# A change to a kernel

A Trainium2 kernel in raw Bass. Each change is traced through the code before it is run; then its result is given, and at the end why.

## The inputs

From the reference program:

~~~python
D_MODEL = 1024
BATCH = 1
SEQ = 512
DEPTH = 2
HEAD_DIM = 64
ROPE_THETA = 10000.0
NORM_EPS = 1e-6
BLOCK = 128
A_HEADS = 6
IDX_HEADS = 8
IDX_DIM = 64
TOPK_MAX = 256
B_GROUPS = ((128, 1), (512, 4), (2048, 16))
B_HEADS_PER_GROUP = 4
B_HEADS = B_HEADS_PER_GROUP * len(B_GROUPS)
C_HEADS = 8
C_KV_HEADS = 2
C_WINDOW = 128
N_BRANCHES = 3
D_FF = 4 * D_MODEL
IN_WIDTHS = (A_HEADS * HEAD_DIM, HEAD_DIM, HEAD_DIM,
             IDX_HEADS * IDX_DIM, IDX_DIM, IDX_HEADS,
             B_HEADS * HEAD_DIM, B_HEADS * HEAD_DIM, B_HEADS * HEAD_DIM,
             C_HEADS * HEAD_DIM, C_KV_HEADS * HEAD_DIM, C_KV_HEADS * HEAD_DIM,
             N_BRANCHES * D_MODEL)
IN_WIDTH = sum(IN_WIDTHS)
CTX_LEN = 256
GRID_W = 64
FOURIER_WIDTH = D_MODEL // 4
N_FOURIER_HEADS = 4
FOURIER_HEAD_DIM = FOURIER_WIDTH // N_FOURIER_HEADS
V_HEAD_DIM = 64
QK_NOPE_DIM = 64
QK_ROPE_DIM = 32
QK_HEAD_DIM = QK_NOPE_DIM + QK_ROPE_DIM
MLA_WIDTH = N_MLA_HEADS * V_HEAD_DIM
N_MOD = 6
def setup_inputs(seed=0):
    out = dict(first_inputs(seed))
    for name, value in second_inputs(seed + 1).items():
        if name != "x":
            out[name + "_2"] = value
    return out
def setup_inputs(seed=0):
    import zlib
    import numpy as np
    out = dict(_drawn_inputs(seed))
    spreads = {}
    factors = {'idx_k_norm': 3.43,
     'sinks': 8.0,
     'ctx_2': 3.958,
     'g_mix_2': 8.0,
     'b_fourier_2': 8.0,
     'g_q_a_2': 8.0,
     'g_kv_a_2': 8.0,
     'g_ffn_2': 6.681,
     'b_dw_2': 6.765,
     'g_final_2': 2.822}
    for name, (base, spread) in spreads.items():
        noise = np.random.default_rng([zlib.crc32(name.encode()), seed]).standard_normal(out[name].shape)
        drawn = base * np.exp(spread * noise) if base else spread * noise
        out[name] = __import__('jax').numpy.asarray(drawn.astype(out[name].dtype))
    for name, factor in factors.items():
        out[name] = (out[name] * factor).astype(out[name].dtype)
    return out
~~~

## The kernel

This version passes the check below. Parts that the changes do not touch are left out, as marked.

~~~python
from contextlib import ExitStack
import numpy as np
import concourse.bass as bass
from concourse import mybir
P = 128
F32 = mybir.dt.float32
F32R = mybir.dt.float32r
I32 = mybir.dt.int32
ACT = mybir.ActivationFunctionType
ALU = mybir.AluOpType
AX = mybir.AxisListType
D = 1024
KT = D // P
T = 512
QB = T // P
DEPTH = 2
HD = 64
# ... lines 18 to 22 left out
TWO_PI = 2.0 * np.pi
ROUND = 1.5 * 2.0 ** 23
A_HEADS, IDX_HEADS, B_HPG, C_HEADS = 6, 8, 4, 8
# ... lines 26 to 32 left out
COL_CK = COL_CQ + C_HEADS * HD
# ... lines 34 to 42 left out
IT_A = IT_IDX + (QB - 1) * IDX_HEADS
IT_B = IT_A + QB * A_HEADS
IT_C = IT_B + QB * B_HPG
ITEMS1 = IT_C + QB * C_HEADS
SX_A, SX_B, SX_C, SOFTS1 = 0, QB * A_HEADS, QB * (A_HEADS + B_HPG), QB * (A_HEADS + B_HPG + C_HEADS)
GROUPS1 = 3 * QB
NORMS1 = 2
# ... lines 50 to 55 left out
def shape_constants():
    q = np.arange(P)[:, None]
    s = np.arange(P)[None, :]
    ok = lambda m: np.where(m, 0.0, NEG).astype(np.float32)
    causal = ok(s <= q)
    free = np.zeros((P, 3 * P), np.float32)
# ... lines 62 to 65 left out
    masks = np.concatenate(parts, axis=1)
    half = HD // 2
    inv = (np.float32(10000.0) ** (-np.arange(half, dtype=np.float32) / np.float32(half))).astype(np.float32)
    inv = np.tile(inv, 4)[:, None]
# ... lines 70 to 76 stand in the diff
HG = 4
FQ, FKV = 384, 128
FF2 = 2816
SM = QH ** -0.5
# ... lines 81 to 86 left out
def tiles2(l):
# ... lines 88 to 90 left out
    for c, (_, pairs, _) in enumerate(FFN_CHUNKS):
# ... lines 92 to 104 left out
def win_steps(l):
# ... lines 106 to 108 left out
    for side, n, c0 in pieces(l, True):
        out.append(("norm", f"mix{l}{side}", KT, n, c0))
# ... lines 111 to 116 left out
    for side, n, c0 in pieces(l):
        out.append(("norm", f"q{l}{side}", 3, n, c0))
# ... lines 119 to 122 left out
    for side, n, c0 in pieces(l, True):
        out.append(("norm", f"kv{l}{side}", 1, n, c0))
# ... lines 125 to 137 left out
def norms2():
    k, n, out = (DEPTH * NORMS1 + 1) * KT, DEPTH * NORMS1 + 1, {}
# ... lines 140 to 165 left out
def shape_constants_2():
    n_freq = RH // 4
    inv = (np.float32(10000.0) ** (-np.arange(n_freq, dtype=np.float32) / np.float32(n_freq))).astype(np.float32)
    t = np.arange(T)
    rows, cols = (t // 64).astype(np.float32), (t % 64).astype(np.float32)
    ang = np.concatenate([rows[:, None] * inv, cols[:, None] * inv], axis=1).astype(np.float32)
    cos, sin = np.cos(ang.astype(np.float64)).T, np.sin(ang.astype(np.float64)).T
    table = np.zeros((P, T))
    table[64:96] = np.concatenate([cos, cos])
    table[96:128] = np.concatenate([-sin, sin])
    table = table.astype(np.float32)
    ropes = np.stack([table * np.float32(SM), table], axis=1)
    def dft(n, reps=1):
        a = 2.0 * np.pi * ((np.arange(n)[:, None] * np.arange(n)[None, :]) % n) / n
# ... lines 180 to 182 left out
    chan = np.concatenate([two(c64), two(s64)], axis=1).astype(np.float32)
    pos = []
    for n in (T, TC):
        c, s_ = dft(n)
        scale = 1.0 / np.sqrt(n * 64.0)
        both = np.stack([c * scale, -s_ * scale], axis=1)
        pos.append(both.reshape(n // P, P, 2, n).transpose(1, 0, 2, 3).reshape(P, -1).astype(np.float32))
    return {"c_ropes": ropes.reshape(P, 2 * T), "c_dft": np.concatenate([chan, *pos], axis=1)}
class Names:
    pass
def place(nc, at, name, shape, dt=F32):
    return nc.alloc_sbuf_tensor_at(name, shape, dt, offset=at), (at + 4 * int(np.prod(shape[1:])) + 31) // 32 * 32
def slab_of(c, l=0, per_layer=0, i=0, step=0):
    return l * per_layer + c + i * step, c % 2, l * (per_layer // 2) + c // 2 + i * (step // 2)
def two_stacks(nc, io, out):
    m, s = Names(), Names()
    with ExitStack() as ctx:
        at = 16512
        m.hT, at = place(nc, at, "hT", [P, KT, T])
        m.wst, at = place(nc, at, "wst", [P, 2, SLAB])
        m.whi, at = place(nc, at, "whi", [P, 2, SLAB], F32R)
# ... lines 204 to 213 stand in the diff
        m.sinT, at = place(nc, at, "sinT", [P, T])
        m.masks, at = place(nc, at, "masks", [P, MASKS])
        a_area = at
        m.AQ, at = place(nc, at, "AQ", [P, 3, T])
        m.AK, at = place(nc, at, "AK", [P, T])
        m.IQ, at = place(nc, at, "IQ", [P, 4, T])
        m.IK, at = place(nc, at, "IK", [P, T])
        m.VA, at = place(nc, at, "VA", [P, QB, HD])
        m.IW, at = place(nc, at, "IW", [P, QB, IDX_HEADS])
        m.CQ, at = place(nc, at, "CQ", [P, 4, T])
        m.CK, at = place(nc, at, "CK", [P, T])
        m.VC, at = place(nc, at, "VC", [P, QB, 2 * HD])
        ma_area = at
        m.MA, at = place(nc, at, "MA", [P, 1152])
        m.ikraw, _ = place(nc, ma_area, "ikraw", [P, T])
        m.iknorm, _ = place(nc, ma_area + 2048, "iknorm", [P, T])
        m.OB, _ = place(nc, ma_area, "OB", [P, QB, 4 * HD])
        m.OC, _ = place(nc, a_area, "OC", [P, QB, 8 * HD])
        m.OA, _ = place(nc, a_area + 8192, "OA", [P, QB, 6 * HD])
        m.mh, _ = place(nc, a_area, "mh", [P, KT, T], F32R)
        m.ml, _ = place(nc, a_area + 16384, "ml", [P, KT, T], F32R)
        b_area = at
        assert a_area + 32768 <= b_area
        m.BQK, at = place(nc, at, "BQK", [P, 12, T])
        m.VB, at = place(nc, at, "VB", [P, QB, 12 * HD])
        m.oh, _ = place(nc, b_area, "oh", [P, 9, T], F32R)
        m.ol, _ = place(nc, b_area + 18432, "ol", [P, 9, T], F32R)
# ... lines 241 to 256 stand in the diff
        m.rows, _ = place(nc, work + 4096, "rows", [P, 2, 256])
        m.sg, _ = place(nc, work, "sg", [P, 6, T])
        m.mt, _ = place(nc, work + 12288, "mt", [P, 2, T])
        m.mtmp, _ = place(nc, work + 16384, "mtmp", [P, T])
        m.ur, _ = place(nc, work, "ur", [P, 2, T])
        m.us, _ = place(nc, work + 4096, "us", [P, 2, T])
        m.of, _ = place(nc, work + 8192, "of", [P, 2, T])
        m.sq, _ = place(nc, work + 10368, "sq", [P, 2, T])
        m.vT, _ = place(nc, work + 10368, "vT", [P, 2, T])
        m.cosR, _ = place(nc, work + 14464, "cosR", [P, T])
        m.sinR, _ = place(nc, work + 16512, "sinR", [P, T])
        m.rik, _ = place(nc, work + 18560, "rik", [P, T])
        m.posi, _ = place(nc, work, "posi", [P, T], I32)
# ... lines 270 to 275 stand in the diff
        m.sm2, at = place(nc, at, "sm2", [P, SMALL2])
        m.mod, at = place(nc, at, "mod", [P, 6, KT, 2])
        m.G, at = place(nc, at, "G", [P, 2, KT, 2])
        m.ropes, at = place(nc, at, "ropes", [P, 2, T])
        base2 = at
        m.fT, at = place(nc, at, "fT", [P, 2, TA])
        o_area = at
        m.O2, at = place(nc, at, "O2", [P, 6, KH * VH])
        m.cqr, _ = place(nc, o_area, "cqr", [P, 3, TA])
        m.ckvr, _ = place(nc, o_area + 9216, "ckvr", [P, TA])
        m.krr, _ = place(nc, o_area + 12288, "krr", [P, 2, TA])
        m.f2h, _ = place(nc, o_area, "f2h", [P, 2, TA], F32R)
        m.f2l, _ = place(nc, o_area + 6144, "f2l", [P, 2, TA], F32R)
        c_area = at
        m.cqh, at = place(nc, at, "cqh", [P, 3, TA], F32R)
        m.cql, at = place(nc, at, "cql", [P, 3, TA], F32R)
        m.ckvh, at = place(nc, at, "ckvh", [P, TA], F32R)
        m.ckvl, at = place(nc, at, "ckvl", [P, TA], F32R)
        m.dft, _ = place(nc, c_area, "dft", [P, 2 * P + QB * 2 * T + 2 * 2 * TC])
        w2_area = at
        m.P2, at = place(nc, at, "P2", [P, 2, TA])
        m.PT2, at = place(nc, at, "PT2", [P, 2, TA])
        m.qs2, at = place(nc, at, "qs2", [P, 2, P])
        m.rt, at = place(nc, at, "rt", [P, 2, T])
        m.den2, at = place(nc, at, "den2", [P, 2, HG])
        m.rden2, at = place(nc, at, "rden2", [P, HG])
        m.nmax2, at = place(nc, at, "nmax2", [P, 2])
        assert at <= 229344, at
        m.AB, _ = place(nc, w2_area, "AB", [P, QB, 2, 2 * P])
        m.f2, _ = place(nc, w2_area + 8192, "f2", [P, 2, T])
        x_area = 16512 + 4 * (KT * T + 6 * SLAB)
        m.Q4, _ = place(nc, x_area, "Q4", [P, HG, TA])
        m.K4, _ = place(nc, x_area + 12288, "K4", [P, HG, TA])
        m.V4, _ = place(nc, x_area + 24576, "V4", [P, 6, HG * VH])
        m.gh, at = place(nc, base2, "gh", [P, KT, TA], F32R)
        m.gl, at = place(nc, at, "gl", [P, KT, TA], F32R)
        m.cg, at = place(nc, at, "cg", [P, T])
        m.cv, at = place(nc, at, "cv", [P, T])
        m.sgl, at = place(nc, at, "sgl", [P, T])
        m.gu, at = place(nc, at, "gu", [P, T])
        m.ot2, at = place(nc, at, "ot2", [P, 2, T])
        assert at <= 229344, at
        n_area = w2_area
        m.sq2, _ = place(nc, n_area, "sq2", [P, 2, T])
        m.sum2, _ = place(nc, n_area + 12288, "sum2", [P, TA])
        m.xn2, _ = place(nc, n_area + 4096, "xn2", [P, 2, T])
        m.rstd2, _ = place(nc, n_area + 8192, "rstd2", [P, T])
        psum = ctx.enter_context(nc.psum_tensor("psum", [P, 8 * 512], F32))
        ps = [psum[:, 512 * b:512 * (b + 1)] for b in range(8)]
        ident, ones = m.cst[:, 0:P], m.cst[:, P:2 * P]
        inv, sign = m.cst[:, 256:257], m.cst[:, 257:258]
        def sem(name):
            return ctx.enter_context(nc.semaphore(name))
        s.consts_in, s.pos_in = sem("consts_in"), sem("pos_in")
# ... lines 330 to 342 left out
        s.ik_sq, s.ik_stat = sem("ik_sq"), sem("ik_stat")
        s.ik_var, s.ik_std = sem("ik_var"), sem("ik_std")
# ... lines 345 to 350 left out
        s.o_ready = sem("o_ready")
        s.ot_done, s.of_ready = sem("ot_done"), sem("of_ready")
        s.oh_ready, s.ol_ready = sem("oh_ready"), sem("ol_ready")
# ... lines 354 to 362 stand in the diff
        s.r_ready, s.r_used = sem("r_ready"), sem("r_used")
        s.h_squared = sem("h_squared")
        s.sm2_in, s.ctx_in = sem("sm2_in"), sem("ctx_in")
# ... lines 366 to 390 left out
        @block.sync
        def _(sp):
            sp.dma_start(m.sm1[:, :], io["small_1"]).then_inc(s.gain_in, 16)
# ... lines 394 to 402 stand in the diff
                    sp.wait_ge(s.hi_ready, 2 * i + slot + 1)
                    sp.wait_ge(s.lo_ready, 2 * i + slot + 1)
                    sp.dma_start(m.wst[:, slot, :],
                                 io["weights"][bass.ds(2 * i + slot, 1)].rearrange("a p n -> p (a n)")
                                 ).then_inc(s.loaded[slot], 16)
            sp.wait_ge(s.final_ready, 1)
            sp.dma_start(out, m.hT[:, :, :]).then_inc(s.out_done, 16)
            sp.wait_ge(s.out_done, 16)
        @block.gpsimd
        def _(pool):
            def stage(item, parity, g, tile_ap, row0, qb):
                if g == 0:
                    pool.wait_ge(s.s_done, item + 1)
                return nc.gpsimd.tensor_copy(
                    m.qs[row0:row0 + HD, parity, g, :],
# ... lines 418 to 423 stand in the diff
                item0 = l * ITEMS1
                hold(pool, s.rope_done, l * ROPES1 + ROPES1 + 2)
                for qb in range(1, QB):
                    with pool.Fori(0, IDX_HEADS // 2) as i:
                        for par in range(2):
                            item = item0 + IT_IDX + (qb - 1) * IDX_HEADS + 2 * i + par
                            stage(item, par, 0, pick(m.IQ, i), par * HD, qb).then_inc(s.q_staged, 1)
                for qb in range(QB):
                    with pool.Fori(0, A_HEADS // 2) as i:
                        for par in range(2):
                            item = item0 + IT_A + qb * A_HEADS + 2 * i + par
                            stage(item, par, 0, pick(m.AQ, i), par * HD, qb).then_inc(s.q_staged, 1)
                for qb in range(QB):
                    with pool.Fori(0, B_HPG // 2) as i:
                        for par in range(2):
                            item = item0 + IT_B + qb * B_HPG + 2 * i + par
                            for g in range(3):
                                last = stage(item, par, g, pick(m.BQK, 2 * g + i), par * HD, qb)
                            last.then_inc(s.q_staged, 1)
                for qb in range(QB):
                    with pool.Fori(0, C_HEADS // 2) as i:
                        for par in range(2):
                            item = item0 + IT_C + qb * C_HEADS + 2 * i + par
                            stage(item, par, 0, pick(m.CQ, i), par * HD, qb).then_inc(s.q_staged, 1)
            for l in range(DEPTH):
                with pool.Fori(0, 3) as hg:
                    hold(pool, s.acc_free, tiles2(l)["hg"] - FREE_OFF + (24 if l == 0 else 20) * (hg + 1) + 4)
                    for n, (qb, j, side) in enumerate(items2(l)):
# ... lines 452 to 456 left out
        def _(pe):
# ... lines 458 to 460 left out
            def columns_tile(bank, slot, kts, col, rh, rl, k0=0, late=()):
                for n, k in enumerate(kts):
# ... lines 463 to 482 left out
            def norm_sums(norm):
                hold(pe, s.sq_ready, (norm + 1) * KT)
                pe.matmul(ps[4][:, :], ones, m.sq[:, 1, :], start=True, stop=True).then_inc(s.sq_used, KT)
            class Group:
                def __init__(self, branch, qb, l):
                    first_item, first_soft, heads = ((IT_A, SX_A, A_HEADS), (IT_B, SX_B, B_HPG),
                                                     (IT_C, SX_C, C_HEADS))[branch]
# ... lines 490 to 502 left out
                def turn(self, i, par):
# ... lines 504 to 509 left out
                    for b, c in enumerate(blocks):
                        last = pe.transpose(ps[bank + b // 4][:, (b % 4) * P:(b % 4 + 1) * P],
                                            m.S[:, par, c:c + P], ident)
                    last.then_inc(s.t_done, 1)
                def weighted(self, i, par):
# ... lines 515 to 519 left out
                    for b, v in enumerate(vs):
# ... lines 521 to 551 left out
            for l in range(DEPTH):
# ... lines 553 to 557 left out
                v = FR_A
                for sl in range(5):
                    slab_split(slab0 + SL_A + sl)
                    for t in range(1 if sl == 4 else 2):
# ... lines 562 to 568 stand in the diff
                        v += 1
                bank_free(v)
                hold(pe, s.vt_ready, 2 * l + 1)
                for j in range(2):
                    for b in range(QB):
                        c = (QB * j + b) * HD
                        last = pe.transpose(ps[v % 4][:, c:c + HD], m.vT[HD:P, j, b * P:(b + 1) * P],
                                            m.cst[HD:P, HD:P])
# ... lines 577 to 585 left out
                pe.matmul(ps[4][0:HD, :], m.cst[0:HD, P:P + HD], m.iknorm[0:HD, :], start=True, stop=True
                          ).then_inc(s.ik_stat, 1)
                pe.wait_ge(s.rstd_ready, l + 1)
                for b in range(QB):
                    last = pe.matmul(ps[5][:, b:b + 1], m.rstd[:, b * P:(b + 1) * P], m.cst[:, 0:1],
# ... lines 591 to 615 left out
                for b in range(QB):
                    last = pe.transpose(ps[v % 4][:, b * P:(b + 1) * P], m.vT[:, 0, b * P:(b + 1) * P], ident)
# ... lines 618 to 625 left out
                            pe.wait_ge(s.r_ready, l * IT_A + IT_IDX + (qb - 1) * IDX_HEADS + 2 * i + par + 1)
                            n = (qb + 1) * P
                            pe.matmul(ps[par][:, 0:n], m.qs[:, par, 0, :], m.IK[:, 0:n], start=True, stop=True
                                      ).then_inc(s.s_done, 1)
# ... lines 630 to 643 stand in the diff
                rows_of(0, 0)
                with pe.Fori(0, ADA_SLABS // 2 - 1) as i:
                    rows_of(i, 1)
                    columns_of(i, 0)
# ... lines 648 to 655 left out
                for n, g in enumerate(groups):
# ... lines 657 to 680 left out
                for j in range(9):
                    src, c = (m.OA, j) if j < 3 else (m.OB, j - 3) if j < 5 else (m.OC, j - 5)
                    pe.wait_ge(s.of_ready, l * 9 + j + 1)
                    for b in range(QB):
                        last = pe.transpose(ps[4 + j % 2][:, b * P:(b + 1) * P], src[:, b, c * P:(c + 1) * P], ident)
                    last.then_inc(s.ot_done, 1)
                hold(pe, s.of_ready, (l + 1) * 9 + 2)
                with pe.Fori(0, 2) as jp:
                    for half in range(2):
# ... lines 690 to 699 left out
                        for b, (kts, k0) in enumerate((((0, 1, 2), 0), ((3, 4), 0), ((0, 1, 2, 3), 5))):
# ... lines 701 to 716 left out
                def up(q, i):
                    for sl in range(2):
                        slab_split(slab0 + SL_MLP + 8 * q + 2 * i + sl)
                        for t in range(2):
                            first = isinstance(q, int) and q == i == sl == t == 0
                            late = [(k, s.x_ready, (l * NORMS1 + 1) * KT + k + 1) for k in range(KT)] if first else ()
# ... lines 723 to 725 left out
                            if first:
                                norm_sums(l * NORMS1 + 1)
# ... lines 728 to 763 left out
            def sums2(name, kt, n):
                k0 = NORMS2[name][0]
                if summed(name):
                    c0 = T if name[-1] == "1" else 0
                    pe.wait_ge(s.sq_ready, k0 + kt)
                    pe.matmul(ps[4][:, 0:n], ones, m.sum2[:, c0:c0 + n], start=True, stop=True).then_inc(s.sq_used, kt)
# ... lines 770 to 780 left out
            for l in range(DEPTH):
# ... lines 782 to 923 left out
                for c, (_, pairs, first) in enumerate(FFN_CHUNKS):
# ... lines 925 to 955 left out
        def _(act):
            def split(slab, slot, turn, tiles):
# ... lines 958 to 960 left out
                act.activation(m.whi[:, slot, :], m.wst[:, slot, :], ACT.Copy).then_inc(s.hi_ready, 1)
            def swap_halves(rope, tile_count, src, rows=P):
# ... lines 963 to 965 left out
                for a in range(0, rows, 64):
                    act.activation(m.xs[a:a + 32, rope[1], :], src[a + 32:a + 64, :], ACT.Copy)
                    last = act.activation(m.xs[a + 32:a + 64, rope[1], :], src[a:a + 32, :], ACT.Copy)
                last.then_inc(s.swap_ready, 1)
            def norm(n):
                act.wait_ge(s.var_ready, n + 1)
                act.activation(m.rstd[:, :], m.rstd[:, :], ACT.Sqrt).then_inc(s.std_ready, 1)
            def head(k, gain):
                act.activation(m.xh[:, k, :], m.hT[:, k, :], ACT.Copy, scale=m.sm1[:, gain + k:gain + k + 1]
                               ).then_inc(s.xh_ready, 1)
            def exponentials(group, i, par):
# ... lines 977 to 980 left out
                act.activation(m.S[:, par, 0:width], m.S[:, par, 0:width], ACT.Exp, bias=m.nmax[:, par:par + 1],
                               scale=-1.0, accum_out=m.den[:, (branch * QB + qb) % 2, bass.ds(col, 1)]
                               ).then_inc(s.exp_ready, 1)
            def copies(group, i, par):
# ... lines 985 to 990 left out
                for b in range(0, nb, 4):
                    w = min(4, nb - b) * P
                    last = act.activation(m.PT[:, par, b * P:b * P + w], ps[bank + b // 4][:, 0:w], ACT.Copy)
                last.then_inc(s.t_copied, 1)
            def soft_of(branch, qb):
# ... lines 996 to 1000 left out
                return SX_C + qb * C_HEADS, near + 1, near // P
# ... lines 1002 to 1012 left out
                if k % 2 == 0:
                    act.wait_ge(s.h_in[k // 2], 16)
                head(k, 0)
# ... lines 1016 to 1022 stand in the diff
            act.wait_ge(s.angles, 2)
            act.activation(m.sinT[:, :], m.ang[:, :], ACT.Sin).then_inc(s.tables, 1)
            for l in range(DEPTH):
# ... lines 1026 to 1037 stand in the diff
                        for t in range(2):
                            j = 2 * sl + t
                            swap_halves((rope0 + RP_B + 4 * i + j, (RP_B + j) % 2), tile0 + TL_B + 4 * i + j + 1,
                                        ps[(FR_B + j) % 4])
                        next_split(SL_B + sl, TL_B + 2 * sl + 2 + 4 * i, i, 2)
                act.wait_ge(s.ik_var, l + 1)
                act.activation(m.rik[0:HD, :], m.rik[0:HD, :], ACT.Sqrt).then_inc(s.ik_std, 1)
# ... lines 1045 to 1054 left out
                for qb in range(1, QB):
                    with act.Fori(0, IDX_HEADS // 2) as i:
                        for par in range(2):
# ... lines 1058 to 1061 left out
                            act.activation(m.R[:, par, 0:n], ps[par][:, 0:n], ACT.Relu, scale=float(HD ** -0.5)
                                           ).then_inc(s.r_ready, 1)
                with act.Fori(0, ADA_SLABS // 2) as i:
                    for slot in range(2):
# ... lines 1066 to 1072 stand in the diff
                group_l = lambda soft: l * SOFTS1 + soft
                groups = [(branch, qb) for branch in range(3) for qb in range(QB)]
                pairs_of = lambda group: (A_HEADS, B_HPG, C_HEADS)[group[0]] // 2
                for n, g in enumerate(groups):
# ... lines 1077 to 1088 left out
                for j in range(9):
                    act.wait_ge(s.ot_done, l * 9 + j + 1)
                    act.wait_ge(s.ol_ready, l * 9 + j - 1) if j >= 2 else None
                    act.activation(m.of[:, j % 2, :], ps[4 + j % 2][:, :], ACT.Copy).then_inc(s.of_ready, 1)
                    act.drain()
                    act.activation(m.oh[:, j, :], m.of[:, j % 2, :], ACT.Copy).then_inc(s.oh_ready, 1)
                with act.Fori(0, 2) as jp:
                    for half in range(2):
# ... lines 1097 to 1106 left out
                        for t in range(2):
                            act.wait_ge(s.mt_ready, l * 8 + 4 * jp + 2 * half + t + 2)
                            act.activation(m.mh[:, bass.ds(4 * jp + 2 * half + t, 1), :].rearrange("p a n -> p (a n)"),
                                           m.mt[:, t, :], ACT.Copy).then_inc(s.mh_ready, 1)
# ... lines 1111 to 1116 left out
                norm(l * NORMS1 + 1)
# ... lines 1118 to 1134 left out
            norm(DEPTH * NORMS1)
# ... lines 1136 to 1139 left out
            def heads2(name, kt, n, dst, shift=None):
                k0 = NORMS2[name][0]
                for k in range(kt):
                    act.wait_ge(s.xn_ready, k0 + k + 1 - X_OFF)
                    src = m.xn2[:, (k0 + k) % 2, 0:n]
                    if shift is None:
                        ins = act.activation(dst(k), src, ACT.Copy)
                    else:
                        ins = act.activation(dst(k), src, ACT.Identity, bias=shift(k))
# ... lines 1149 to 1151 left out
            act.wait_ge(s.sq_ready, (DEPTH * NORMS1 + 1) * KT)
            act.dma_start(m.sm2[:, :], io["small_2"]).then_inc(s.sm2_in, 16)
            act.dma_start(m.cT[:, :, :], io["ctx_t"]).then_inc(s.ctx_in, 16)
            act.dma_start(m.ropes[:, :, :].rearrange("p a n -> p (a n)"), io["c_ropes"]).then_inc(s.ctx_in, 16)
# ... lines 1156 to 1159 left out
            for l in range(DEPTH):
# ... lines 1161 to 1218 left out
                act.dma_start(m.dft[:, :], io["c_dft"]).then_inc(s.dft_in, 16)
                n = 12 * l
                for j in range(6):
                    for side, w, _ in lat_con:
# ... lines 1223 to 1225 left out
                        act.activation(m.ot2[:, n % 2, 0:w], ps[6 + n % 2][:, 0:w], ACT.Copy).then_inc(s.ot2_copied, 1)
                        act.drain()
                        act.activation(x_dst(side)(2 + j), m.ot2[:, n % 2, 0:w], ACT.Copy).then_inc(s.oth_ready, 1)
                        n += 1
                n, f = (0, 0) if l == 0 else (12, 4)
                for side, w, c0 in lat_con:
# ... lines 1232 to 1237 left out
                    for c in range(2):
# ... lines 1239 to 1241 left out
                        act.activation(m.f2[:, c, 0:w], ps[6 + c][:, 0:w], ACT.Copy).then_inc(s.f2_copied, 1)
                        act.drain()
                        act.activation(m.f2h[:, c, c0:c0 + w], m.f2[:, c, 0:w], ACT.Copy).then_inc(s.f2h_ready, 1)
# ... lines 1245 to 1259 left out
                for c, (pair0, pairs, first) in enumerate(FFN_CHUNKS):
                    with act.Fori(0, pairs // 2) as i:
                        for sl in range(2):
                            for side, n, c0 in lat_con:
# ... lines 1264 to 1279 left out
                                act.activation(m.sgl[:, 0:n], m.cg[:, 0:n], ACT.Silu).then_inc(s.silu_ready, 1)
                                hold(act, s.gu_ready, at + 2)
                                act.activation(m.gh[:, bass.ds(u, 1), c0:c0 + n].rearrange("p a n -> p (a n)"),
                                               m.gu[:, 0:n], ACT.Copy).then_inc(s.gh_ready, 1)
# ... lines 1284 to 1288 left out
        def _(dve):
            STT, TT, TS = nc.vector.scalar_tensor_tensor, nc.vector.tensor_tensor, nc.vector.tensor_scalar
            def split(slab, slot):
                dve.wait_ge(s.hi_ready, slab + 3)
                TT(m.wlo[:, slot, :], m.wst[:, slot, :], m.whi[:, slot, :].bitcast(F32), ALU.subtract
                   ).then_inc(s.lo_ready, 1)
            def rotate(rope, src, dests, cos, sin, rows=P, frees=None):
                dve.drain()
                dve.wait_ge(s.swap_ready, rope[0] + 1)
                xs = m.xs[0:rows, rope[1], :]
                ins = TT(m.xc[0:rows, :], src[0:rows, :], cos[0:rows, :], ALU.mult)
                if frees:
                    ins.then_inc(s.acc_free, frees)
                TT(xs, xs, sin[0:rows, :], ALU.mult)
                dve.drain()
                for r0, r1, dst in dests:
                    ins = TT(dst, m.xc[r0:r1, :], m.xs[r0:r1, rope[1], :], ALU.add)
# ... lines 1306 to 1308 left out
            def squares(h):
                dve.drain()
                TT(m.sq[:, 0, :], h, h, ALU.mult)
                dve.drain()
                TT(m.sq[:, 1, :], m.sq[:, 1, :], m.sq[:, 0, :], ALU.add)
            def stats(n, split_between=None):
# ... lines 1315 to 1318 left out
                TS(m.rstd[:, :], ps[4][:, :], 1.0 / D, EPS, ALU.mult, ALU.add).then_inc(s.var_ready, 1)
# ... lines 1320 to 1322 left out
            def tail(n, k, gain):
                dve.wait_ge(s.xh_ready, n * KT + k + 1)
                STT(m.xl[:, k, :], m.hT[:, k, :], m.sm1[:, gain + k:gain + k + 1], m.xh[:, k, :].bitcast(F32),
                    ALU.mult, ALU.subtract).then_inc(s.x_ready, 1)
            def attention(item0, soft0, pairs, segs, width, parts, normalize_before, sink=None):
                def item(i, par):
# ... lines 1329 to 1331 left out
                    nmax = m.nmax[:, par:par + 1]
                    hold(dve, s.s_done, item0 + 2 * i + par + 3)
                    if sink is not None:
                        least = m.S[:, par, width - 1:width]
                        nc.vector.tensor_copy(least, sink(par, i))
                        dve.drain()
                    for bank, c0, w, mask in segs(par):
                        ins = nc.vector.tensor_tensor_reduce(
                            m.S[:, par, c0:c0 + w], ps[bank][:, 0:w], mask, -(HD ** -0.5), least, ALU.add, ALU.min,
                            nmax)
                        least = nmax
# ... lines 1343 to 1357 left out
            def normalize(group, soft_end, heads, dst):
                dve.wait_ge(s.pv_done, soft_end + 2)
                nc.vector.reciprocal(m.rden[:, 0:heads], m.den[:, group % 2, 0:heads])
                dve.drain()
                TT(dst.rearrange("p (h d) -> p h d", d=HD),
                   ps[6 + group % 2][:, 0:heads * HD].rearrange("p (h d) -> p h d", d=HD),
                   m.rden[:, 0:heads].unsqueeze(2).broadcast_to([P, heads, HD]), ALU.mult).then_inc(s.o_ready, 1)
# ... lines 1365 to 1376 left out
            dve.sem_inc(s.xn_ready, DEPTH * NORMS1 * KT)
            split(0, 0)
            dve.wait_ge(s.gain_in, 16)
            for k in range(KT):
# ... lines 1381 to 1412 stand in the diff
                TT(m.BQK[:, 0:half, :], m.BQK[:, 0:half, :], m.BQK[:, half:2 * half, :], ALU.add)
                dve.drain()
                half //= 2
            TT(m.sq[:, 1, :], m.BQK[:, 0, :], m.BQK[:, 1, :], ALU.add)
            dve.wait_ge(s.tables, 2)
            TS(m.sinT[:, :], m.sinT[:, :], sign, None, ALU.mult)
            dve.drain()
            for l in range(DEPTH):
                slab0, tile0, rope0 = l * SLABS1, l * TILES1, l * ROPES1
                stats(l * NORMS1)
                TT(m.cosR[:, :], m.cosT[:, :], m.rstd[:, :], ALU.mult)
                TT(m.sinR[:, :], m.sinT[:, :], m.rstd[:, :], ALU.mult).then_inc(s.rstd_ready, 1)
# ... lines 1425 to 1429 left out
                for sl in range(5):
                    if sl < 4:
                        for t in range(2):
                            tile = r
                            src = ps[(FR_A + tile) % 4]
                            if tile < 3:
                                dst = whole(m.AQ[:, tile, :])
                            elif tile == 3:
                                dst = [(0, HD, m.AK[0:HD, :]), (0, HD, m.AK[HD:P, :])]
                            else:
                                dst = whole(m.IQ[:, tile - 4, :])
                            if tile == 3:
                                dve.wait_ge(s.swap_ready, rope0 + r + 1)
                                TT(m.vT[HD:P, 0, :], src[HD:P, :], m.rstd[HD:P, :], ALU.mult)
                            rotate((rope0 + r, r % 2), src, dst, m.cosR, m.sinR, frees=1)
                            r += 1
                    if sl == 4:
                        dve.wait_ge(s.acc_ready, tile0 + 9)
                        TT(m.vT[HD:P, 1, :], ps[(FR_A + 8) % 4][HD:P, :], m.rstd[HD:P, :], ALU.mult
# ... lines 1449 to 1456 left out
                        TS(m.IW[:, :, :], turned[:, 1, :, 0:IDX_HEADS], float(np.float32(IDX_HEADS ** -0.5)), None,
                           ALU.mult).then_inc(s.acc_free, 8)
                    next_split(SL_A + sl)
                with dve.Fori(0, 3) as i:
                    for sl in range(2):
                        for t in range(2):
                            j = 2 * sl + t
                            rotate((rope0 + RP_B + 4 * i + j, (RP_B + j) % 2), ps[(FR_B + j) % 4],
                                   whole(col(m.BQK, 4 * i + j)), m.cosR, m.sinR, frees=1)
                        next_split(SL_B + sl, i, 2)
                dve.wait_ge(s.ik_stat, l + 1)
                TS(m.rik[0:HD, :], ps[4][0:HD, :], 1.0 / HD, EPS, ALU.mult, ALU.add).then_inc(s.ik_var, 1)
                dve.wait_ge(s.ik_std, l + 1)
                nc.vector.reciprocal(m.rik[0:HD, :], m.rik[0:HD, :])
                dve.drain()
                STT(m.iknorm[0:HD, :], m.ikraw[0:HD, :], m.sm1[0:HD, 40 + l:41 + l], m.rik[0:HD, :],
# ... lines 1473 to 1478 left out
                for sl in range(3):
                    for b in range(QB):
                        t = 4 * sl + b
                        dve.wait_ge(s.acc_ready, tile0 + TL_BV + t + 1)
                        TS(m.VB[:, b, sl * 256:(sl + 1) * 256], ps[(FR_BV + t) % 4][:, 0:256], m.rtok[:, b:b + 1], None,
                           ALU.mult).then_inc(s.acc_free, 1)
                    next_split(SL_BV + sl)
                for t in range(4):
                    r = RP_C + t
                    rotate((rope0 + r, r % 2), ps[(FR_C + t) % 4], whole(m.CQ[:, t, :]), m.cosR, m.sinR, frees=1)
                    if t % 2:
                        next_split(SL_C + t // 2)
                rotate((rope0 + RP_C + 4, (RP_C + 4) % 2), ps[(FR_C + 4) % 4], whole(m.CK[:, :]), m.cosR, m.sinR, frees=1)
                dve.wait_ge(s.acc_ready, tile0 + TL_C + 6)
                TT(m.vT[:, 0, :], ps[(FR_C + 5) % 4][:, :], m.rstd[:, :], ALU.mult).then_inc(s.vt_ready, 1)
# ... lines 1494 to 1500 left out
                for qb in range(1, QB):
                    n = (qb + 1) * P
                    acc = m.MA[:, offs[qb]:offs[qb] + n]
                    nc.vector.tensor_copy(acc, m.masks[:, M_CAUSAL + 512 - n:M_CAUSAL + 512])
                    with dve.Fori(0, IDX_HEADS // 2) as i:
                        for par in range(2):
                            dve.drain()
                            dve.wait_ge(s.r_ready, l * IT_A + IT_IDX + (qb - 1) * IDX_HEADS + 2 * i + par + 3)
                            STT(acc, m.R[:, par, 0:n], m.IW[:, qb, bass.ds(2 * i + par, 1)], acc,
                                ALU.mult, ALU.add).then_inc(s.r_used, 1)
# ... lines 1511 to 1526 left out
                for branch in range(3):
                    for qb in range(QB):
# ... lines 1529 to 1531 left out
                        it0, sx0, heads, dst = ((IT_A, SX_A, A_HEADS, m.OA), (IT_B, SX_B, B_HPG, m.OB),
# ... lines 1533 to 1591 left out
                for sl in range(4):
                    for t in range(2):
                        j = 2 * sl + t
                        dve.wait_ge(s.acc_ready, tile0 + TL_WO + j + 1)
                        TT(m.hT[:, j, :], m.hT[:, j, :], ps[(FR_WO + j) % 4][:, :], ALU.add).then_inc(s.acc_free, 1)
# ... lines 1597 to 1602 left out
                for q in range(4):
# ... lines 1604 to 1621 left out
                    for sl in range(4):
                        for t in range(2):
# ... lines 1624 to 1626 left out
                            TT(h, h, ps[(FR_MLP + j) % 4][:, :], ALU.add).then_inc(s.acc_free, 1)
# ... lines 1628 to 1638 left out
            def norm2(name, kt, n, src, gain, shift=None, dst=None, width=D):
# ... lines 1640 to 1650 left out
                TS(m.rstd2[:, 0:n], ps[4][:, 0:n], 1.0 / width, EPS, ALU.mult, ALU.add).then_inc(s.var_ready, 1)
# ... lines 1652 to 1654 left out
                def normed(k):
                    xn = m.xn2[:, (k0 + k) % 2, 0:n]
                    STT(xn, src(k), gain(k), m.rstd2[:, 0:n], ALU.mult, ALU.mult).then_inc(s.xn_ready, 1)
# ... lines 1658 to 1682 left out
            for l in range(DEPTH):
# ... lines 1684 to 1711 left out
                for step in win_steps(l):
# ... lines 1713 to 1730 left out
                    elif step[0] == "tile":
# ... lines 1732 to 1734 left out
                        if c < 6:
                            dst = m.cqr[:, c, c0:c0 + n] if c < 3 else (
                                m.ckvr[:, c0:c0 + n] if c == 3 else m.fT[:, c - 4, c0:c0 + n])
                            nc.vector.tensor_copy(dst, bank[:, 0:n]).then_inc(s.acc_free, 1)
# ... lines 1739 to 1750 left out
                with dve.Fori(0, 3) as hg:
                    tile = tl["hg"]
                    for j in range(HG):
                        for side, n, c0 in lat_con:
# ... lines 1755 to 1765 left out
                            else:
                                TS(m.Q4[0:QH, j, T:TA], bank[0:QH, 0:n], SM, None, ALU.mult).then_inc(s.acc_free, 1)
# ... lines 1768 to 1840 left out
                def gated_residual(t, gate, col, side, n, with_squares):
                    h, g = residual(side)(col), m.mod[:, gate, col, side:side + 1]
                    STT(h, ps[t % 4][:, 0:n], g, h, ALU.mult, ALU.add).then_inc(s.acc_free, 1)
# ... lines 1844 to 1939 left out
def _stream_2(w_in, w_fourier, w_q_b, w_kv_b, w_out, w_up, w_down):
    slabs = []
    for l in range(DEPTH):
# ... lines 1943 to 1958 left out
        for pair0, pairs, _ in FFN_CHUNKS:
# ... lines 1960 to 1962 left out
            rows = w_down[l][pair0 * P:(pair0 + pairs) * P]
# ... lines 1964 to 1975 left out
def kernel(**inputs):
# ... lines 1977 to 1990 left out
    io = {}
    for name, v in arrays.items():
        io[name] = nc.dram_tensor(name, v.shape, mybir.dt.from_np(v.dtype), kind="ExternalInput").ap()
# ... lines 1994 to 1997 left out
~~~

## The check

Each version is built for the chip and then run in the instruction-level simulator with its race detector on. The run must end, and the outputs must be finite and agree with the reference within bounds. A version can fail by a data race, a semaphore race, a deadlock, NaN or inf, wrong values, a read of memory that it has not written, or a refusal by the build. The simulator fills memory that was never written with NaN and refuses most reads of bytes that still belong to an earlier tile. The race detector takes semaphore waits and drains, with what follows from them, as order. Queue order serves between TensorE's matmuls and transposes, except in the row-tile case below; on another engine it does not order a compute instruction's write after an earlier compute instruction's read, whatever the distance. It also counts as data races, when nothing orders them, two engines on one PSUM bank and 32-partition quadrant, reads included; two matmuls from different row tiles of one tiling mode into one bank and quadrant; and two Pool instructions in which different Q7 cores both read or both write the same 16 partitions, the cores being counted from each operand's start partition. A wait on an engine's compute instruction covers its earlier compute instructions. Most reads of SBUF or PSUM bytes last written under another tensor's name are refused, padding included.

## Change 1, to the kernel above

~~~diff
--- before.py
+++ after.py
@@ -70,7 +70,9 @@
     sign = np.where((np.arange(P) // half) % 2 == 0, -1.0, 1.0).astype(np.float32)[:, None]
     ident = np.eye(P, dtype=np.float32)
     ones = np.ones((P, P), np.float32)
-    return {"c_masks": masks, "c_ident": np.concatenate([ident, ones, inv, sign], axis=1)}
+    pick = np.zeros((P, 2), np.float32)
+    pick[0::32, 0] = pick[1::32, 1] = 1.0
+    return {"c_masks": masks, "c_ident": np.concatenate([ident, ones, inv, sign, pick], axis=1)}
 TC = 256
 TA = T + TC
 KH, QH, RH, VH = 12, 96, 32, 64
@@ -204,10 +206,9 @@
         m.wlo, at = place(nc, at, "wlo", [P, 2, SLAB], F32R)
         m.xh, at = place(nc, at, "xh", [P, KT, T], F32R)
         m.xl, at = place(nc, at, "xl", [P, KT, T], F32R)
-        m.cst, at = place(nc, at, "cst", [P, 258])
+        m.cst, at = place(nc, at, "cst", [P, 260])
         m.sm1, at = place(nc, at, "sm1", [P, 74])
-        m.nsink, at = place(nc, at, "nsink", [P, 2 * C_HEADS])
-        m.cs, at = place(nc, at, "cs", [P, KT, 2])
+        m.nsink, m.rden, m.nmax = m.sm1[:, 42:58], m.sm1[:, 58:70], m.sm1[:, 70:72]
         m.mods, at = place(nc, at, "mods", [P, DEPTH, 6 * KT * 2])
         region = at
         m.cosT, at = place(nc, region, "cosT", [P, T])
@@ -241,16 +242,15 @@
         m.uh, _ = place(nc, b_area, "uh", [P, KT, T], F32R)
         m.ul, _ = place(nc, b_area + 16384, "ul", [P, KT, T], F32R)
         work = at
-        m.S, at = place(nc, at, "S", [P, 2, 1296])
+        m.S, at = place(nc, at, "S", [P, 2, 1280])
         m.PT, at = place(nc, at, "PT", [P, 2, 1280])
         m.qs, at = place(nc, at, "qs", [P, 2, 3, P])
         m.den, at = place(nc, at, "den", [P, 2, 12])
-        m.rden, at = place(nc, at, "rden", [P, 12])
-        m.nmax, at = place(nc, at, "nmax", [P, 2])
         m.top8, at = place(nc, at, "top8", [P, 8])
+        m.cs, at = place(nc, at, "cs", [P, KT, 32])
         m.rstd, at = place(nc, at, "rstd", [P, T])
         m.rtok, at = place(nc, at, "rtok", [P, QB])
-        assert at <= 229344, at
+        assert at <= 229376, at
         m.xs, _ = place(nc, work, "xs", [P, 2, T])
         m.xc, _ = place(nc, work + 4096, "xc", [P, T])
         m.R, _ = place(nc, work, "R", [P, 2, T])
@@ -270,6 +270,7 @@
         m.ang, _ = place(nc, work + 2048, "ang", [P, T])
         m.turns, _ = place(nc, work + 4096, "turns", [P, T])
         m.red, _ = place(nc, work + 6144, "red", [P, T])
+        m.part, _ = place(nc, work + 8192, "part", [P, T])
         m.cT, at = place(nc, region, "cT", [P, KT, TC])
         m.xch, at = place(nc, at, "xch", [P, KT, TC], F32R)
         m.xcl, at = place(nc, at, "xcl", [P, KT, TC], F32R)
@@ -354,9 +355,9 @@
         s.mt_ready, s.mh_ready, s.m_ready = sem("mt_ready"), sem("mh_ready"), sem("m_ready")
         s.relu_ready = sem("relu_ready")
         s.uh_ready = sem("uh_ready")
-        s.angles, s.tables = sem("angles"), sem("tables")
+        s.ang_raw, s.angles, s.tables = sem("ang_raw"), sem("angles"), sem("tables")
         s.ada_turned, s.row_copied = sem("ada_turned"), sem("row_copied")
-        s.cs_ready, s.ada_used = sem("cs_ready"), sem("ada_used")
+        s.cs_clear, s.cs_ready, s.ada_used = sem("cs_clear"), sem("cs_ready"), sem("ada_used")
         s.vt_ready = sem("vt_ready")
         s.part_free = sem("part_free")
         s.masks_in = sem("masks_in")
@@ -394,9 +395,10 @@
             sp.dma_start(m.wst[:, 0, :], io["weights"][0]).then_inc(s.loaded[0], 16)
             for k in range(0, KT, 2):
                 sp.dma_start(m.hT[:, k:k + 2, :], io["x_t"][:, k:k + 2, :]).then_inc(s.h_in[k // 2], 16)
+                if k == 0:
+                    sp.dma_start(m.posi[:, :], io["pos"]).then_inc(s.pos_in, 16)
+                    sp.dma_start(m.cst[:, :], io["c_ident"]).then_inc(s.consts_in, 16)
             sp.dma_start(m.wst[:, 1, :], io["weights"][1]).then_inc(s.loaded[1], 16)
-            sp.dma_start(m.cst[:, :], io["c_ident"]).then_inc(s.consts_in, 16)
-            sp.dma_start(m.posi[:, :], io["pos"]).then_inc(s.pos_in, 16)
             sp.dma_start(m.masks[:, :], io["c_masks"]).then_inc(s.masks_in, 16)
             with sp.Fori(1, SLABS_ALL // 2) as i:
                 for slot in range(2):
@@ -418,6 +420,27 @@
                     tile_ap[row0:row0 + HD, qb * P:(qb + 1) * P])
             def pick(buf, i):
                 return buf[:, bass.ds(i, 1), :].rearrange("p a n -> p (a n)")
+            nc.gpsimd.memset(m.cs[:, :, :], 0.0).then_inc(s.cs_clear, 1)
+            c1 = 6.28125
+            c2 = float(np.float32(np.round((TWO_PI - c1) * 2 ** 19) / 2 ** 19))
+            c3 = float(np.float32(TWO_PI - c1 - c2))
+            pool.wait_ge(s.ang_raw, 1)
+            for which, dst in ((0, m.red), (1, m.ang)):
+                scalars = nc.gpsimd.tensor_scalar
+                pool.drain()
+                scalars(m.turns[:, :], m.ang[:, :], 1.0 / TWO_PI, 0.25 if which == 0 else 0.0, ALU.mult, ALU.add)
+                pool.drain()
+                scalars(m.turns[:, :], m.turns[:, :], ROUND, -ROUND, ALU.add, ALU.add)
+                for n, c in enumerate((c1, c2, c3)):
+                    pool.drain()
+                    scalars(m.part[:, :], m.turns[:, :], -c, None, ALU.mult)
+                    pool.drain()
+                    nc.gpsimd.tensor_tensor(dst[:, :], m.part[:, :], (m.ang if n == 0 else dst)[:, :], ALU.add)
+                pool.drain()
+                if which == 0:
+                    scalars(dst[:, :], dst[:, :], float(np.pi / 2), None, ALU.add)
+                    pool.drain()
+                scalars(dst[:, :], dst[:, :], 3.1415925, -3.1415925, ALU.min, ALU.max).then_inc(s.angles, 1)
             nc.gpsimd.memset(m.qs[:, :, :, :], 0.0)
             pool.drain()
             for l in range(DEPTH):
@@ -562,7 +585,7 @@
                         bank_free(v)
                         late = [(k, s.x_ready, l * NORMS1 * KT + k + 1) for k in range(KT)] if v == FR_A else ()
                         done(columns_tile(v % 4, (SL_A + sl) % 2, range(KT), t * P, m.xh, m.xl, late=late))
-                        if v == (3 if l == 0 else 0):
+                        if v == (2 if l == 0 else 0):
                             if l == 0:
                                 pe.wait_ge(s.consts_in, 16)
                             norm_sums(l * NORMS1)
@@ -630,14 +653,15 @@
                 def rows_of(i, slot):
                     pe.wait_ge(s.loaded[slot], 16 * ((l * SLABS1 + SL_ADA) // 2 + i + 1))
                     for k in range(KT):
-                        last = pe.matmul(ps[5 + slot][0:2, 0:256], m.cs[:, k, :], m.wst[:, slot, k * 256:(k + 1) * 256],
-                                         start=k == 0, stop=k == KT - 1)
+                        rows = slice(32 * (k % 4), 32 * (k % 4) + 32)
+                        last = pe.matmul(ps[5 + slot][rows, 0:256], m.cs[:, k, :],
+                                         m.wst[:, slot, k * 256:(k + 1) * 256], start=k < 4, stop=k >= 4)
                     last.then_inc(s.ada_used, 1)
                 def columns_of(i, slot):
                     pe.wait_ge(s.row_copied, l * ADA_SLABS + 2 * i + slot + 1)
                     for t in range(2):
                         last = pe.matmul(ps[7][:, bass.ds(8 * i + 4 * slot + 2 * t, 2)],
-                                         m.rows[0:2, slot, t * P:(t + 1) * P], m.cst[0:2, 0:2], start=True, stop=True)
+                                         m.rows[:, slot, t * P:(t + 1) * P], m.cst[:, 258:260], start=True, stop=True)
                     last.then_inc(s.ada_turned, 1)
                 pe.wait_ge(s.cs_ready, 1)
                 hold(pe, s.gate_free, l * 24 + 4)
@@ -1016,7 +1040,8 @@
             split(1, 1, 0, None)
             for k in range(KT):
                 act.activation(m.BQK[:, k, :], m.hT[:, k, :], ACT.Square).then_inc(s.h_squared, 1)
-            act.activation(m.cs[:, :, :], m.sm1[:, 58:74].rearrange("p (k s) -> p k s", s=2), ACT.Silu
+            act.wait_ge(s.cs_clear, 1)
+            act.activation(m.cs[:, :, 0:2], m.sm1[:, 58:74].rearrange("p (k s) -> p k s", s=2), ACT.Silu
                            ).then_inc(s.cs_ready, 1)
             act.wait_ge(s.angles, 1)
             act.activation(m.cosT[:, :], m.red[:, :], ACT.Sin).then_inc(s.tables, 1)
@@ -1026,12 +1051,15 @@
                 tile0, rope0, free0 = l * TILES1, l * ROPES1, l * FREES1
                 def next_split(c, tiles, i=0, step=0):
                     split(*slab_of(c + 2, l, SLABS1, i, step), tile0 + tiles)
-                norm(l * NORMS1)
+                if l == 0:
+                    act.wait_ge(s.tables, 2)
                 r = RP_A
                 for sl, tiles, count in ((0, (0, 1), 2), (1, (2, 3), 4), (2, (4, 5), 6), (3, (6, 7), 8), (4, (), 9)):
                     for t in tiles:
                         swap_halves((rope0 + r, r % 2), tile0 + t + 1, ps[(FR_A + t) % 4])
                         r += 1
+                    if sl == 0:
+                        norm(l * NORMS1)
                     next_split(SL_A + sl, count)
                 with act.Fori(0, 3) as i:
                     for sl in range(2):
@@ -1066,7 +1094,7 @@
                         act.wait_ge(s.ada_used, l * ADA_SLABS + 2 * i + slot + 1)
                         act.sem_inc(s.hi_ready, 1)
                         act.sem_inc(s.lo_ready, 1)
-                        act.activation(m.rows[0:2, slot, :], ps[5 + slot][0:2, 0:256], ACT.Copy
+                        act.activation(m.rows[:, slot, :], ps[5 + slot][:, 0:256], ACT.Copy
                                        ).then_inc(s.row_copied, 1)
                 for sl in range(2):
                     split(*slab_of(SL_MERGE + sl, l, SLABS1), tile0 + TL_C + 9)
@@ -1381,32 +1409,14 @@
                 if k % 2 == 0:
                     dve.wait_ge(s.h_in[k // 2], 16)
                 tail(0, k, 0)
+                if k == 1:
+                    dve.wait_ge(s.pos_in, 16)
+                    nc.vector.tensor_copy(m.ang[:, :], m.posi[:, :])
+                    dve.drain()
+                    dve.wait_ge(s.consts_in, 16)
+                    TS(m.ang[:, :], m.ang[:, :], inv, None, ALU.mult).then_inc(s.ang_raw, 1)
             split(1, 1)
-            dve.wait_ge(s.pos_in, 16)
-            dve.wait_ge(s.consts_in, 16)
-            c1 = 6.28125
-            c2 = float(np.float32(np.round((TWO_PI - c1) * 2 ** 19) / 2 ** 19))
-            c3 = float(np.float32(TWO_PI - c1 - c2))
-            nc.vector.tensor_copy(m.ang[:, :], m.posi[:, :])
-            dve.drain()
-            TS(m.ang[:, :], m.ang[:, :], inv, None, ALU.mult)
-            for which, dst in ((0, m.red), (1, m.ang)):
-                dve.drain()
-                TS(m.turns[:, :], m.ang[:, :], 1.0 / TWO_PI, 0.25 if which == 0 else 0.0, ALU.mult, ALU.add)
-                dve.drain()
-                TS(m.turns[:, :], m.turns[:, :], ROUND, -ROUND, ALU.add, ALU.add)
-                dve.drain()
-                STT(dst[:, :], m.turns[:, :], -c1, m.ang[:, :], ALU.mult, ALU.add)
-                dve.drain()
-                STT(dst[:, :], m.turns[:, :], -c2, dst[:, :], ALU.mult, ALU.add)
-                dve.drain()
-                STT(dst[:, :], m.turns[:, :], -c3, dst[:, :], ALU.mult, ALU.add)
-                dve.drain()
-                if which == 0:
-                    TS(dst[:, :], dst[:, :], float(np.pi / 2), None, ALU.add)
-                    dve.drain()
-                TS(dst[:, :], dst[:, :], 3.1415925, -3.1415925, ALU.min, ALU.max).then_inc(s.angles, 1)
-            TS(m.nsink[:, :], m.sm1[:, 42:58], -1.0, None, ALU.mult)
+            TS(m.nsink, m.nsink, -1.0, None, ALU.mult)
             dve.wait_ge(s.h_squared, KT)
             half = KT // 2
             while half > 1:
~~~

### Trace

1. Hunks in order.
- `c_ident` gains `pick`, two columns, giving 260.
- `cst` is 260 wide. `nsink`, `rden`, `nmax` become views of `sm1` columns 42:58, 58:70, 70:72. The old `cs` is dropped.
- `S` goes from 1296 to 1280 per parity. `cs` becomes [P, 8, 32] after `top8`. The assert limit becomes 229376.
- `part` is placed at work + 8192. Semaphores `ang_raw` and `cs_clear` are new.
- SP loads `posi` and `cst` earlier.
- Pool clears `cs` and takes over the angle reduction, all before its `qs` memset.
- PE runs `norm_sums` after v == 2. `rows_of` uses four column quadrants, and `columns_of` uses `cst[:, 258:260]`.
- ACT waits `cs_clear`, writes `cs[:, :, 0:2]`, waits `tables` 2 in layer 0, calls `norm` after the first two swaps, and copies all 128 partitions of `rows`.
- DVE makes only the raw angles and negates `nsink` in place.

2. `sm1` views. The `small_1` DMA fills 74 columns. ACT reads 58:74 once, in the Silu for `cs`. DVE writes `nmax` (70:72) only in attention, after `s_done` of items whose staging waits `rope_done`. The ropes need ACT's `swap_ready`, and those swaps stand after the Silu on ACT. A wait on an ACT instruction covers its earlier ones, so the read is ordered. `nsink` is negated in place by its own engine, once, for both layers. Whether a left-out line reads 42:58 in its positive form cannot be seen.

3. Ada product. `rows` for k = 0..3 are 0:32, 32:64, 64:96 and 96:128, and k = 4..7 repeat them. `start=k < 4` opens each quadrant once, and the PSUM page states that the bits are cleared per bank × quadrant written, so k = 1 leaves quadrant 0's bits alone. k = 4 adds onto k = 0. Rows 32q and 32q + 1 hold the two sides' partial sums, and the others are zero because `cs` columns 2..31 were cleared. `pick[0::32, 0]` and `pick[1::32, 1]` add the four quadrants: correct. All matmuls use K = 128, hence one row tile. Every one of the 128 rows copied has been written.

4. `cs` order: Pool's memset increments `cs_clear`, ACT waits for 1 and then writes, and PE waits `cs_ready`. That is transitive and closed.

5. Angles. DVE waits `pos_in`, converts, drains, multiplies and increments `ang_raw`. Pool waits 1. For which = 0: turns, rounding, then part = -c·turns and an addition into `red`, drained between; all are SBUF operands, legal for Pool. For which = 1 `dst` is `ang`: n = 0 reads and writes `ang` in place, after `turns` was formed. ACT takes `red` at `angles` 1 and `ang` at 2. Splitting the multiply-add leaves c1·turns and c2·turns exact for small turns, so values stay close.

6. Reuse of those bytes: `xs` lies at work 0..4096, over `posi` and `ang`. ACT now swaps before `norm`, and `act.wait_ge(s.tables, 2)` stands ahead of the first swap, so the Sin reads have completed. `xc` at 4096..6144 lies over `turns`; DVE writes it after `swap_ready`, which follows Sin and `angles` 2. Closed.

7. New turn order, layer 0. PE does v = 0, 1, 2 and then `norm_sums`, while banks 0..3 start free. ACT's swaps want tiles 0 and 1, which come before that. ACT's `norm` then waits `var_ready`, which DVE gives after `ps[4]`. DVE's first rotation follows. No cycle: v = 4 is the first tile that needs a freed bank, and slab 1 for v = 2 and 3 was split beforehand.

8. Space: 16512 + 16384 + 49152 (SLAB = 2048, from 8 × 256) + 32768 = 114816. Adding `cst` 1056, `sm1` 320, `mods` 768, and `cosT` and `sinT` 4096 gives 121056. The buffers from `AQ` to `VC` are 31872 and `MA` 4608, giving 157536. `BQK` 24576 and `VB` 12288 give 194400. The work part is 10240 + 10240 + 3072 + 96 + 32 + 1024 + 2048 + 32 = 26784, so the end is 221184 + 4·MASKS. With MASKS at 2048 that is exactly 229376, which the new assert allows. MASKS is left out. The old version bounds it at 2208, so a refusal is not fully excluded.

9. Shrinking `S` moves all that follows it, while the overlays keep literal offsets from `work`. Which of them now cross a boundary? Before, `S` was 10368 bytes, `PT` ran 10368..20608, and `qs` began at 20608. Now `S` ends at 10240, `PT` runs 10240..20480, and `qs` runs 20480..23552. The overlays are `sq` and `vT` 10368..14464, `cosR` ..16512, `sinR` ..18560 and `rik` 18560..20608. Formerly `rik` ended exactly where `qs` began. Now 128 bytes, 20480..20608, are shared: `rik` columns 480..511 and `qs` parity 0, g 0, columns 0..31.

10. Who touches them? Pool: `nc.gpsimd.memset(m.qs[:, :, :, :], 0.0)`, then `pool.drain()`. DVE: `TS(m.rik[0:HD, :], ps[4][0:HD, :], ...)` over all 512 columns, partitions 0..63. ACT: `act.activation(m.rik[0:HD, :], m.rik[0:HD, :], ACT.Sqrt)`.
Do the values survive? Staging for par 0 rewrites rows 0..63, all 128 columns, and the zero rows 64..127 are never touched by `rik`. Staging waits `rope_done` of the whole layer, after the last `rik` read. So, once memset is done, values and names are sound.

11. Is the memset itself ordered before DVE's `rik` write? Pool's increments before it are `cs_clear` and two of `angles`, and all precede the memset in queue order, so waits on them do not cover it. The memset carries no `then_inc`. Pool's next increment that another engine waits for is `q_staged`, after `hold(pool, s.rope_done, l * ROPES1 + ROPES1 + 2)`, which itself needs ropes that come after `rik`. DVE's route to the `rik` write is `ik_stat` from PE, with nothing from Pool past `angles`. In the other direction nothing makes the memset wait on DVE's `rik` write. The two writes of partitions 0..63, 128 bytes, are unordered. The drain orders only Pool's own work.

12. Layer 1's `rik` write comes after layer 0's PE reads of `qs`, ordered through the score and output chain. Only the layer 0 pair is open.

13. Weighing: space probably fits exactly, and the ada product, angles and turn order hold. The memset of `qs` against the `rik` write is a write-write pair with no path between them on any schedule, and the detector goes by waits, not by time. In practice the memset would finish long before, so values would be right. The forecast is a data race in layer 0, with a build refusal over space as a distant second.

Verdict before the run: it fails with a data race (chance of passing: 5 in 100).

### Result

The version failed with a data race.

~~~text
RaceCondition: Single-core race (core 0)
WRITE(rik_106) without proper synchronization with prior op WRITE(qs_86) which is Pool instruction #26, but this WRITE is only synchronized with Pool instructions through #25.
Prior Instruction I-239 :  PL Memset out=[dt.float32@qs_86_set:[[768, 128], [1, 768]]] mode=Const constant=0 
Current Instruction I-19594 : DVE TensorScalarPtr wait:S[ik_stat]>=1 out=[dt.float32@rik_106_set:[[512, 64], [1, 512]]] in=[dt.float32@psum_set+2048:[[4096, 64], [1, 512]], 0.015625, 0.000001] op0=AluOpType.mult reverse0=False op1=AluOpType.add reverse1=False apply_transpose=False is_tensor_scalar_addr=False is_scalar_tensor_tensor=False is_tensor_tensor_scan=False negate_second_output=False  update:S[ik_var]++1
~~~

## Trying a fix

Step 11 found this pair: Pool instruction #26 is the `qs` memset, and DVE's `rik` write is covered only through #25. Step 9's 128 shared bytes are the root. Shifting `sq` through `rik` down 128 restores their distances to `PT` and `qs`, without an added wait.

~~~diff
--- before.py
+++ after.py
@@ -262,9 +262,9 @@
         m.us, _ = place(nc, work + 4096, "us", [P, 2, T])
         m.of, _ = place(nc, work + 8192, "of", [P, 2, T])
-        m.sq, _ = place(nc, work + 10368, "sq", [P, 2, T])
-        m.vT, _ = place(nc, work + 10368, "vT", [P, 2, T])
-        m.cosR, _ = place(nc, work + 14464, "cosR", [P, T])
-        m.sinR, _ = place(nc, work + 16512, "sinR", [P, T])
-        m.rik, _ = place(nc, work + 18560, "rik", [P, T])
+        m.sq, _ = place(nc, work + 10240, "sq", [P, 2, T])
+        m.vT, _ = place(nc, work + 10240, "vT", [P, 2, T])
+        m.cosR, _ = place(nc, work + 14336, "cosR", [P, T])
+        m.sinR, _ = place(nc, work + 16384, "sinR", [P, T])
+        m.rik, _ = place(nc, work + 18432, "rik", [P, T])
         m.posi, _ = place(nc, work, "posi", [P, T], I32)
         m.ang, _ = place(nc, work + 2048, "ang", [P, T])
~~~

`rik` now covers 18432..20480 and ends where `qs` begins, so the memset shares no byte with it. `sq` and `vT` start at 10240, exactly where `S` and `part` end. Against `of`, `sg`, `mt` and `mtmp` the shift creates no new overlapping pair, and the total space is unchanged. The remaining risk is a later fault hidden by the first, in the ada product, the `sm1` views or left-out lines. A pass is likely. Chance of passing: 77 in 100.

The patched version passed the check.

The pass confirms that parting the 128 bytes cures the fault: the layer 0 pair no longer shares memory, so the unsignalled memset needs no order toward `rik`. No wait is added and no part of change 1 is given up. The run tests neither the other mend, the memset moved ahead of both `s.angles` increments, nor timing, and the patched version was not run on a chip. The forecast's feared second fault did not appear.

## Why change 1 failed

The deciding rule is the check's: waits and drains, with what follows from them, order two engines, and a drain on Pool speaks for Pool alone. The Trainium skill's overview page also calls unsynced concurrent access to one memory a real hazard. Before the change the two tensors only touched, so the unsignalled memset was harmless. A late memset would zero part of `rik`. No wait in change 1 makes the memset come first. This was not run on a chip.

The trace in hindsight. The forecast was right, and steps 9 to 11 decided it.

The byte sums of step 8 recount correctly, 221184 + 4·MASKS and the bound of 2208. The doubt over a build refusal is settled, because the kernel was built and ran. Steps 2 and 12 lean on left-out lines, for `nsink` and for the layer 0 chain. Step 13's "would finish long before" is a guess about timing, not run. The patched version keeps the ada product, the angles on Pool, the turn order and the `sm1` views, and passes the check with them.

To carry over. When a change resizes a buffer in an area whose overlays use literal offsets, recompute the start and end of each overlay against the buffers that moved. For each new overlap between two engines in which at least one side writes, either part the bytes or check that the later access waits, directly or through other engines, on an increment of the earlier access itself or, for a compute access, of a later compute instruction of its engine or one issued behind a drain there.
